# A change to a kernel

A Trainium2 kernel in Tile for eight cores. Each change is traced through the code before it is run; then its result is given, and at the end why.

## The inputs

From the reference program:

~~~python
D_MODEL = 2048
BATCH = 1
SEQ = 512
DEPTH = 1
HEAD_DIM = 64
ATT_WIDTH = 1024
RWKV_WIDTH = 1024
MIX_WIDTH = ATT_WIDTH + RWKV_WIDTH
N_ATT_HEADS = ATT_WIDTH // HEAD_DIM
N_RWKV_HEADS = RWKV_WIDTH // HEAD_DIM
DIL_PATTERNS = ((128, 1), (512, 4), (2048, 16))
ATT_BLOCK = 128
ROPE_THETA = 10000.0
DECAY_LORA = 64
AAA_LORA = 64
GATE_LORA = 160
NORM_EPS = 1e-5
LNX_EPS = 64e-5
SHIFT_WIDTH = 3 * RWKV_WIDTH + DECAY_LORA + AAA_LORA + GATE_LORA
IN_WIDTH = 4 * ATT_WIDTH + SHIFT_WIDTH + RWKV_WIDTH
kernel_name = 'hymba_rwkv7_dilated_attention_hybrid'
_first_inputs = setup_float32
_narrow_inputs = setup_float32
~~~

The reference program's inputs, by name, type and shape, before any split over the cores:

~~~text
x: bfloat16 [1, 512, 2048]
norm_g: bfloat16 [1, 2048]
w_in: bfloat16 [1, 2048, 8480]
shift_mu: bfloat16 [1, 3360]
w0: bfloat16 [1, 1024]
w2: bfloat16 [1, 64, 1024]
a0: bfloat16 [1, 1024]
a2: bfloat16 [1, 64, 1024]
g2: bfloat16 [1, 160, 1024]
k_k: bfloat16 [1, 1024]
k_a: bfloat16 [1, 1024]
r_k: bfloat16 [1, 16, 64]
lnx_g: bfloat16 [1, 1024]
lnx_b: bfloat16 [1, 1024]
w_out: bfloat16 [1, 2048, 2048]
final_g: bfloat16 [2048]
~~~

## The kernel

This version passes the check below. Parts that the changes do not touch are left out, as marked.

~~~python
import math
import ml_dtypes
import numpy as np
import concourse.bass as bass
from concourse import mybir
BF = mybir.dt.bfloat16
F32 = mybir.dt.float32
AF = mybir.ActivationFunctionType
ALU = mybir.AluOpType
AX = mybir.AxisListType
G8 = [list(range(8))]
EIGHT = ("core_a", "core_b", "hbm")
C = 64
NCH = 8
KAPPA = 0.5 * math.exp(-0.5)
def input_shard_spec():
    return {
# ... lines 18 to 21 left out
        "g2": (None, None, EIGHT),
# ... lines 23 to 28 left out
def _bf_consts():
    p = np.arange(128)
    h, s = p // 64, p % 64
    parts = {}
    parts["identc"] = 0.625 * np.eye(128)
    parts["stack"] = (s[:, None] == np.arange(64)[None, :]).astype(np.float32)
    rot = np.zeros((128, 128), np.float32)
    for m in range(128):
        if m % 64 < 32:
            rot[m + 32, m] = -1.0
        else:
            rot[m - 32, m] = 1.0
    parts["rotk"] = rot
# ... lines 42 to 48 stand in the diff
    parts["maskar"] = np.concatenate([ma, mr], axis=1)
    for lv in range(1, 7):
        b, hb = 2**lv, 2 ** (lv - 1)
        parts[f"lm{lv}"] = (
            same
            * ((s[:, None] // b) == (t[None, :] // b))
            * ((s[:, None] // hb) % 2 == 0)
            * ((t[None, :] // hb) % 2 == 1)
        )
    rel = p[:, None] + 384 - np.arange(512)[None, :]
    n = (
        ((rel >= 0) & (rel <= 128)).astype(np.float32)
# ... lines 61 to 63 left out
    parts["abias"] = np.where(n > 0, np.log(np.maximum(n, 1.0)) / 0.625, -1e30)
    return parts
def _f32_consts():
    p = np.arange(128)
    parts = {}
    inv = 10000.0 ** (-np.arange(0, 64, 2, dtype=np.float32) / 64.0)
    ang = np.arange(512, dtype=np.float32)[None, :] * inv[p % 32][:, None]
    parts["cos"] = np.cos(ang)
    parts["sin"] = np.sin(ang)
    return parts
def _pack(parts, dt):
    off, o = {}, 0
    for k, v in parts.items():
        off[k] = (o, v.shape[1])
        o += v.shape[1]
    return np.concatenate([np.asarray(v, np.float32) for v in parts.values()], axis=1).astype(dt), off
def kernel(tc, ins, outs):
    nc = tc.nc
    x = ins["x"][0]
    W = ins["w_in"][0]
    WO = ins["w_out"][0]
    out = outs[0][0]
# ... lines 86 to 91 stand in the diff
    from contextlib import ExitStack
    with ExitStack() as es:
        P = es.enter_context(tc.sbuf_pool(name="main", bufs=1))
        P2 = es.enter_context(tc.sbuf_pool(name="rot2", bufs=2))
        P4 = es.enter_context(tc.sbuf_pool(name="rot4", bufs=4))
        P3 = es.enter_context(tc.sbuf_pool(name="rot3", bufs=3))
        PWT = es.enter_context(tc.sbuf_pool(name="wts", bufs=3))
        PW = es.enter_context(tc.psum_pool(name="pwork", bufs=3))
        PA = es.enter_context(tc.psum_pool(name="patt", bufs=2))
        PP = es.enter_context(tc.psum_pool(name="pproj", bufs=2))
        PO = es.enter_context(tc.psum_pool(name="py", bufs=1))
        def wk(shape=(128, 512), dt=F32):
            return PW.tile(list(shape), dt, name="wk", tag="wk")
        def wa(shape=(128, 512), dt=F32):
            return PA.tile(list(shape), dt, name="wa", tag="wa")
        pid = nc.sync.partition_id()
        cb = P.tile([128, cb_np.shape[1]], BF, name="cb")
        cf = P.tile([128, cf_np.shape[1]], F32, name="cf")
        def cB(k):
            o, n = cbo[k]
            return cb[:, o : o + n]
        def cF(k):
            o, n = cfo[k]
# ... lines 115 to 121 stand in the diff
        nc.scalar.dma_start(out=gnrow[:], in_=ins["norm_g"][0].rearrange("(k p) -> k p", p=128))
        nc.scalar.dma_start(out=identf[:], in_=idf_d[:, :])
# ... lines 124 to 147 stand in the diff
        g2b = P.tile([128, 128], BF, name="g2b")
        nc.gpsimd.memset(w2p[:], 0.0)
        nc.gpsimd.memset(a2p[:], 0.0)
        nc.gpsimd.memset(g2b[:], 0.0)
        MU_R, MU_K, MU_V, MU_L, W0_, A0_, KK_, KA_, RK_, LG_, LB_ = 0, 1, 2, 3, 6, 7, 8, 9, 10, 11, 12
        nc.gpsimd.dma_start(
            out=vrow[0:3, :], in_=mu[0:3072].rearrange("(a n) -> a n", a=3)[:, bass.ds(pida * 128, 128)])
        nc.gpsimd.dma_start(out=vrow[3:5, :], in_=mu[3072:3328].rearrange("(a n) -> a n", a=2))
        nc.gpsimd.dma_start(out=vrow[5:6, :], in_=mu[3232:3360].rearrange("(a n) -> a n", a=1))
        for i, k_ in ((KK_, "k_k"), (W0_, "w0"), (A0_, "a0"), (KA_, "k_a"), (LG_, "lnx_g"), (LB_, "lnx_b")):
            nc.gpsimd.dma_start(out=vrow[i : i + 1, :], in_=ins[k_][:, :])
# ... lines 159 to 182 stand in the diff
        nc.vector.tensor_copy(out=gf[:], in_=ps_gn[:])
        ps_v = wk((128, 16))
        nc.tensor.matmul(ps_v[:, 0:13], lhsT=vrow[0:13, :], rhs=ident[0:13, 0:13], start=True, stop=True)
        vf = P.tile([128, 16], F32, name="vf")
        nc.scalar.activation(out=vf[:, 0:13], in_=ps_v[:, 0:13], func=AF.Copy)
        vd = P.tile([128, 16], F32, name="vd")
        nc.gpsimd.tensor_scalar(out=vd[:, 0:6], in0=vf[:, 0:6], scalar1=-1.0, scalar2=1.0, op0=ALU.mult, op1=ALU.add)
        nc.gpsimd.tensor_scalar(out=vd[:, 6:10], in0=vf[:, 6:10], scalar1=0.5, scalar2=None, op0=ALU.mult)
        nc.gpsimd.tensor_scalar(out=vd[:, 15:16], in0=vf[:, KA_ : KA_ + 1], scalar1=-0.5, scalar2=1.0, op0=ALU.mult, op1=ALU.add)
        mhalf = P.tile([128, 8], F32, name="mhalf")
        nc.gpsimd.memset(mhalf[:], -0.5)
        ones_f = P.tile([128, 512], BF, name="ones_f")
        nc.gpsimd.memset(ones_f[:], 1.0)
        AR = P.tile([128, NCH, 3, 128], BF, name="AR")
        Bbd = P.tile([128, NCH, 128], BF, name="Bbd")
        Kbd = P.tile([128, NCH, 128], BF, name="Kbd")
        Vbd = P.tile([128, NCH, 128], BF, name="Vbd")
        Ybd = P.tile([128, NCH, 128], BF, name="Ybd")
        kz = P.tile([128, 2, 512], BF, name="kz")
# ... lines 202 to 252 stand in the diff
        def fill(ns):
            done[0] += ns
            while done[0] > 0 and fillers:
                cost, fn = fillers.pop(0)
                fn()
                done[0] -= cost
        def proj_fill(w, after):
            box = []
# ... lines 261 to 303 stand in the diff
        sq = P4.tile([128, 512], BF, name="sq", tag="b4")
# ... lines 305 to 314 stand in the diff
            s_ = slice(h * 64, h * 64 + 64)
            nc.gpsimd.tensor_copy(out=Vbd[s_, :, h * 64 : h * 64 + 64], in_=v0[s_, :].rearrange("p (c t) -> p c t", c=NCH))
        ps_rb = wk()
        spread(rin[:], 8, ps_rb)
        kkn = P4.tile([128, 512], BF, name="kkn", tag="b4")
        nc.vector.scalar_tensor_tensor(out=kkn[:], in0=k0[:], scalar=vf[:, KK_ : KK_ + 1], in1=ps_rb[:], op0=ALU.mult, op1=ALU.mult)
# ... lines 321 to 333 stand in the diff
        box = {}
        def after_zr(ps):
            box["zz"] = silu2(ps, "zz")
        def gate():
            ps_g = wa()
            nc.tensor.matmul(ps_g[:], lhsT=g2a[:], rhs=lor(1), start=True, stop=False)
            nc.tensor.matmul(ps_g[:], lhsT=g2b[:], rhs=lor(2), start=False, stop=True)
            nc.vector.scalar_tensor_tensor(out=gz[:], in0=box["zz"][:], scalar=0.5, in1=ps_g[:], op0=ALU.mult, op1=ALU.mult)
        def bonus():
            rk = P4.tile([128, 512], BF, name="rk", tag="b4")
            nc.gpsimd.tensor_tensor(out=rk[:], in0=r0[:], in1=k1[:], op=ALU.mult)
            brk = P.tile([128, 128], BF, name="brk")
            nc.gpsimd.tensor_scalar(out=brk[:], in0=cB("bones"), scalar1=vf[:, RK_ : RK_ + 1], scalar2=None, op0=ALU.mult)
            ps_b = wa()
            nc.tensor.matmul(ps_b[:], lhsT=brk[:], rhs=rk[:], start=True, stop=True)
            nc.vector.tensor_tensor(out=bo[:], in0=ps_b[:], in1=v0[:], op=ALU.mult)
            nc.scalar.activation(out=bo[:], in_=bo[:], func=AF.Identity, bias=vf[:, LB_ : LB_ + 1])
        srs = [None, None]
        def ynorm_a(g):
            ysq = P2.tile([128, 4, 64], F32, name="ysq")
            nc.scalar.activation(out=ysq[:], in_=psY[g], func=AF.Square)
            rsd = P2.tile([128, 4], F32, name="rsd")
            nc.vector.tensor_reduce(out=rsd[:], in_=ysq[:], axis=AX.X, op=ALU.add)
            nc.vector.tensor_scalar(out=rsd[:], in0=rsd[:], scalar1=1.0 / 64, scalar2=64e-5, op0=ALU.mult, op1=ALU.add)
            nc.gpsimd.tensor_tensor(out=rsd[:], in0=rsd[:], in1=mhalf[:, 0:4], op=ALU.pow)
            gs = slice(4 * g, 4 * g + 4)
            nc.vector.tensor_copy(out=Ybd[0:64, gs, 0:64], in_=psY[g][0:64])
            nc.scalar.activation(out=Ybd[64:128, gs, 64:128], in_=psY[g][64:128], func=AF.Copy)
            srs[g] = P2.tile([128, 4, 64], BF, name="sr")
            nc.vector.tensor_tensor(
                out=srs[g][:], in0=cB("stack").unsqueeze(1).to_broadcast([128, 4, 64]), in1=rsd[:].unsqueeze(2).to_broadcast([128, 4, 64]), op=ALU.mult)
        def ynorm_b(g):
            ps = wk((128, 4, 64))
            for j in range(4):
                nc.tensor.matmul(ps[:, j, :], lhsT=Ybd[:, 4 * g + j, :], rhs=srs[g][:, j, :], start=True, stop=True)
            tt_ = P2.tile([128, 256], BF, name="yt")
            sl = slice(256 * g, 256 * g + 256)
            nc.vector.scalar_tensor_tensor(
                out=tt_[:], in0=ps[:].rearrange("p a b -> p (a b)"), scalar=vf[:, LG_ : LG_ + 1], in1=bo[:, sl], op0=ALU.mult, op1=ALU.add)
            nc.vector.tensor_tensor(out=mixr[:, sl], in0=tt_[:], in1=gz[:, sl], op=ALU.mult)
# ... lines 374 to 382 stand in the diff
            box["raw"] = raw
        def rope_b(writes):
            raw = box["raw"]
            pr = wa()
            nc.tensor.matmul(pr[:], lhsT=cB("rotk"), rhs=raw[:], start=True, stop=True)
            m1 = P3.tile([128, 512], F32, name="m1", tag="f32a")
            nc.gpsimd.tensor_tensor(out=m1[:], in0=raw[:], in1=cF("cos"), op=ALU.mult)
            m2 = P3.tile([128, 512], F32, name="m2", tag="f32a")
            nc.vector.tensor_tensor(out=m2[:], in0=pr[:], in1=cF("sin"), op=ALU.mult)
            for dst, s_ in writes:
                nc.gpsimd.tensor_tensor(out=dst, in0=m1[s_, :], in1=m2[s_, :], op=ALU.add)
        def va_part(t):
            if t == 0:
# ... lines 396 to 405 stand in the diff
        def qk(i, h):
            if not PT:
                PTT = P.tile([128, 2, 4, 512], BF, name="PTT", tag="L")
                PT.extend([PTT[:, 0], PTT[:, 1]])
            n = 128 * (i + 1)
            ps = wa()
            nc.tensor.matmul(ps[:, 0:n], lhsT=qT[:, i * 128 : (i + 1) * 128], rhs=kz[:, h, 0:n], start=True, stop=False)
            nc.tensor.matmul(ps[:, 0:n], lhsT=cB("identc"), rhs=cB("abias")[:, 384 - 128 * i : 512], start=False, stop=True)
            nm = P4.tile([128, 1], F32, name="nm")
            nc.vector.tensor_reduce(out=nm[:], in_=ps[:, 0:n], axis=AX.X, op=ALU.max, negate=True)
            pn = P4.tile([128, 512], BF, name="pn")
            den = P4.tile([128, 1], F32, name="den")
            nc.scalar.activation(out=pn[:, 0:n], in_=ps[:, 0:n], func=AF.Exp, bias=nm[:], accum_out=den[:])
            rden = P4.tile([128, 1], F32, name="rden")
            nc.vector.reciprocal(out=rden[:], in_=den[:])
            dg = P4.tile([128, 128], BF, name="dg")
            nc.scalar.activation(out=dg[:], in_=ident, func=AF.Copy, scale=rden[:])
            box["at", i, h] = pn, dg
        def tr(i, h):
            n = 128 * (i + 1)
            pn, dg = box["at", i, h]
            ps2 = PP.tile([128, 512], F32, name="ps2", tag="proj")
            for j in range(i + 1):
                nc.tensor.matmul(ps2[:, j * 128 : (j + 1) * 128], lhsT=pn[:, j * 128 : (j + 1) * 128], rhs=dg[:], start=True, stop=True)
            dst, src = PT[h][:, 0 : i + 1, i * 128 : (i + 1) * 128], ps2[:, 0:n].rearrange("p (j q) -> p j q", j=i + 1)
            nc.scalar.activation(out=dst, in_=src, func=AF.Copy)
        def pv(g):
            q0 = 256 * g
            ps_o = wa((128, 256))
            for h in range(2):
                for j in range(2 * g + 2):
                    c0 = max(q0, j * 128)
                    nc.tensor.matmul(
                        ps_o[h * 64 : h * 64 + 64, c0 - q0 : 256], lhsT=va[:, j, h * 64 : h * 64 + 64], rhs=PT[h][:, j, c0 : q0 + 256],
                        start=(j == 0), stop=(j == 2 * g + 1))
            nc.vector.scalar_tensor_tensor(
                out=mixa[:, q0 : q0 + 256], in0=ps_o[:], scalar=0.5, in1=box["zza"][:, q0 : q0 + 256], op0=ALU.mult, op1=ALU.mult)
            gather(mga[:, g], mixa[:, q0 : q0 + 256])
        def out_att(g):
            box["pso", g] = PP.tile([128, 2, 256], F32, name="pso", tag="proj")
            nc.tensor.matmul(box["pso", g][:], lhsT=ident, rhs=xres[:, 2 * g : 2 * g + 2, :], start=True, stop=False)
            for i in range(2):
                for R in range(8):
                    nc.tensor.matmul(box["pso", g][:, i, :], lhsT=mga[:, g, R, i * 128 : i * 128 + 128], rhs=wo[:, R, :], start=False, stop=False)
        def out_half(g):
            pso = box["pso", g]
            for i in range(2):
                for R in range(8):
                    nc.tensor.matmul(
                        pso[:, i, :], lhsT=mgr[:, g, R, i * 128 : i * 128 + 128], rhs=wo[:, 8 + R, :], start=False, stop=(R == 7 and i == 1))
            out_tile(2 * g)
            out_tile(2 * g + 1)
        def out_tile(t):
            g, i = t // 2, t % 2
            pso = box["pso", g]
            ob = P2.tile([128, 129], F32, name="ob")
            jk = P2.tile([128, 256], BF, name="jk")
            nc.scalar.activation(out=jk[:], in_=pso[:, i, :], func=AF.Square, accum_out=ob[:, 128:129])
            nc.vector.tensor_tensor(out=ob[:, 0:128].bitcast(BF), in0=pso[:, i, :], in1=fg[:], op=ALU.mult)
            og = xrt[:, t * 1032 : t * 1032 + 1032].rearrange("p (r f) -> p r f", r=8)
            gather(og, ob[:])
            rf = P2.tile([128, 1], F32, name="rf")
            nc.vector.tensor_reduce(out=rf[:], in_=og[:, :, 128:129].rearrange("p r j -> p j r"), axis=AX.X, op=ALU.add)
            nc.vector.tensor_scalar(out=rf[:], in0=rf[:], scalar1=1.0 / 2048, scalar2=1e-5, op0=ALU.mult, op1=ALU.add)
            nc.gpsimd.tensor_tensor(out=rf[:], in0=rf[:], in1=mhalf[:, 0:1], op=ALU.pow)
            oj = og[:, :, 0:128].bitcast(BF)
# ... lines 472 to 478 stand in the diff
        proj_fill(w_ka, lambda ps: (rope_b([(qT[:], slice(0, 128))]), rope_a(ps, 1.0)))
        fillers.append((262, lambda: rope_b([(kz[0:64, 0, :], slice(0, 64)), (kz[64:128, 1, :], slice(64, 128))])))
        zr_q_k, fillers = fillers, []
        order = [(i, h) for i in (3, 2, 1, 0) for h in range(2)]
        att = []
        for u in range(len(order) + 2):
            if u < len(order):
                att.append((131 * (order[u][0] + 1), lambda u=u: qk(*order[u])))
            if u >= 2:
                att.append((66 * (order[u - 2][0] + 1), lambda u=u: tr(*order[u - 2])))
        for t in range(4):
            fillers.append((1050, lambda t=t: va_part(t)))
        proj_fill(w_za, after_za)
        mixed = []
        while att or fillers:
# ... lines 494 to 509 stand in the diff
        mid = st[:, 0:512].rearrange("p (c t) -> p c t", c=NCH)[:, :, 32:33]
        dd = P.tile([128, NCH, C + 1], F32, name="dd", tag="A")
        for i, j in ((0, 64), (64, 65)):
            nc.vector.tensor_tensor(
                out=dd[:, :, i:j], in0=st[:, i : i + 512].rearrange("p (c t) -> p c t", c=NCH)[:, :, 0 : j - i] if i == 0 else
                st[:, 1:513].rearrange("p (c t) -> p c t", c=NCH)[:, :, 63:64],
                in1=mid.to_broadcast([128, NCH, j - i]), op=ALU.subtract)
        def as_c(t):
            return t[:].rearrange("p (c t) -> p c t", c=NCH)
# ... lines 519 to 521 left out
        nc.scalar.activation(out=as_c(Ek), in_=dd[:, :, 1:65], func=AF.Exp, scale=KAPPA)
        nc.scalar.activation(out=as_c(Ea), in_=dd[:, :, 0:64], func=AF.Exp, scale=-KAPPA)
        nc.scalar.activation(out=as_c(Er), in_=dd[:, :, 1:65], func=AF.Exp, scale=-KAPPA)
# ... lines 525 to 527 left out
        nc.scalar.activation(out=ff[:], in_=fd[:], func=AF.Exp, scale=-KAPPA)
        km = P4.tile([128, 512], BF, name="km", tag="b4")
        nc.vector.tensor_scalar(out=km[:], in0=tha[:], scalar1=vd[:, KA_ : KA_ + 1], scalar2=vd[:, 15:16], op0=ALU.mult, op1=ALU.add)
        k1 = P.tile([128, 512], BF, name="k1")
        nc.vector.tensor_tensor(out=k1[:], in0=k0[:], in1=km[:], op=ALU.mult)
        av = P4.tile([128, 512], BF, name="av", tag="b4")
        nc.vector.tensor_scalar(out=av[:], in0=tha[:], scalar1=0.5, scalar2=0.5, op0=ALU.mult, op1=ALU.add)
        bv_ = P4.tile([128, 512], BF, name="bv_", tag="b4")
        nc.vector.tensor_tensor(out=bv_[:], in0=kkn[:], in1=av[:], op=ALU.mult)
        def bdmul(dst, a, b):
            for h in range(2):
                s_ = slice(h * 64, h * 64 + 64)
                nc.vector.tensor_tensor(
                    out=dst(h), in0=a[s_, :].rearrange("p (c t) -> p c t", c=NCH),
                    in1=b[s_, :].rearrange("p (c t) -> p c t", c=NCH), op=ALU.mult)
# ... lines 543 to 547 left out
        LT = P.tile([128, NCH, 5, 128], BF, name="LT")
        identb = ident.unsqueeze(1).to_broadcast([128, 4, 128])
        maskb = cB("maskar").unsqueeze(1).to_broadcast([128, 2, 256])
        def chunk_mats(c2, src, o, act):
            ps = wk((128, 2, 256))
            for j in range(2):
                nc.tensor.matmul(ps[:, j, :], lhsT=src[:, c2 + j, :], rhs=AR[:, c2 + j, 0:2, :].rearrange("p a b -> p (a b)"), start=True, stop=True)
            if act:
                raw = P2.tile([128, 2, 256], BF, name="ltr")
                nc.scalar.activation(out=raw[:], in_=ps[:], func=AF.Copy)
                ps = raw
            nc.vector.tensor_tensor(out=LT[:, c2 : c2 + 2, o : o + 2, :].rearrange("p c a b -> p c (a b)"), in0=ps[:], in1=maskb, op=ALU.mult)
        def masked(lv, g, eng, nm):
            al = P2.tile([128, 4, 128], BF, name=nm)
            eng.tensor_tensor(out=al[:], in0=LT[:, 4 * g : 4 * g + 4, 0, :], in1=cB(f"lm{lv}").unsqueeze(1).to_broadcast([128, 4, 128]), op=ALU.mult)
# ... lines 563 to 566 left out
        def inv_init(g):
            al = masked(1, g, nc.vector, f"Xp{g}")
            TT[g] = P2.tile([128, 4, 128], BF, name=f"TT{g}")
            nc.vector.tensor_tensor(out=TT[g][:], in0=al[:], in1=identb, op=ALU.add)
            Al[1, g] = masked(2, g, nc.vector if g == 0 else nc.gpsimd, f"al{g}")
            ps = wk((128, 4, 128))
            for j in range(4):
                nc.tensor.matmul(ps[:, j, :], lhsT=TT[g][:, j, :], rhs=ident, start=True, stop=True)
            T[g] = P2.tile([128, 4, 128], BF, name=f"T{g}")
            nc.scalar.activation(out=T[g][:], in_=ps[:], func=AF.Copy)
        Xs = [None, None]
        def inv_x(lv, g):
            ps = wk((128, 4, 128))
            for j in range(4):
                nc.tensor.matmul(ps[:, j, :], lhsT=Al[lv, g][:, j, :], rhs=T[g][:, j, :], start=True, stop=True)
            Xs[g] = P2.tile([128, 4, 128], BF, name=f"Xp{g}")
            nc.vector.tensor_tensor(out=Xs[g][:], in0=ps[:], in1=identb, op=ALU.add)
            if lv < 5:
                Al[lv + 1, g] = masked(lv + 2, g, nc.vector if g == 0 else nc.gpsimd, f"al{g}")
        def inv_t(lv, g):
            if lv < 5:
                ps3 = wk((128, 4, 128))
                for j in range(4):
                    nc.tensor.matmul(ps3[:, j, :], lhsT=TT[g][:, j, :], rhs=Xs[g][:, j, :], start=True, stop=True)
                Tn = P2.tile([128, 4, 128], BF, name=f"T{g}")
                nc.scalar.activation(out=Tn[:], in_=ps3[:], func=AF.Copy)
                T[g] = Tn
            ps2 = wk((128, 4, 128))
            for j in range(4):
                nc.tensor.matmul(ps2[:, j, :], lhsT=Xs[g][:, j, :], rhs=TT[g][:, j, :], start=True, stop=True)
            TTn = P2.tile([128, 4, 128], BF, name=f"TT{g}")
            (nc.scalar.activation(out=TTn[:], in_=ps2[:], func=AF.Copy) if g == 0 else nc.vector.tensor_copy(out=TTn[:], in_=ps2[:]))
            TT[g] = TTn
        Anat = P.tile([128, NCH, 128], BF, name="Anat")
        Knat = P.tile([128, NCH, 128], BF, name="Knat")
        def natural(src, dst, sc, g):
            ps = wk((128, 4, 128), BF)
            for j in range(4):
                nc.tensor.transpose(out=ps[:, j, :], in_=src(4 * g + j), identity=ident)
            nc.scalar.activation(out=dst, in_=ps[:], func=AF.Copy, scale=sc)
        def nat_a(g):
            natural(lambda c: AR[:, c, 0, :], Anat[:, 4 * g : 4 * g + 4], -1.0, g)
        def nat_b(g):
            natural(lambda c: Bbd[:, c, :], LT[:, 4 * g : 4 * g + 4, 4, :], 1.0, g)
        def nat_k(g):
            natural(lambda c: Kbd[:, c, :], Knat[:, 4 * g : 4 * g + 4], 1.0, g)
# ... lines 613 to 620 left out
        Vs = P.tile([128, NCH, 64], BF, name="Vs")
        W1 = P.tile([128, NCH, 64], BF, name="W1")
        for lv in range(1, 6):
# ... lines 624 to 628 left out
            elif lv == 3:
                ps = wk((128, NCH, 64))
                for c in range(NCH):
                    nc.tensor.matmul(ps[:, c, :], lhsT=Vbd[:, c, :], rhs=cB("cstack"), start=True, stop=True)
                nc.scalar.activation(out=Vs[:], in_=ps[:], func=AF.Copy)
            elif lv == 4:
                ps = wk((128, NCH, 64))
                for c in range(NCH):
                    nc.tensor.matmul(ps[:, c, :], lhsT=LT[:, c, 2, :], rhs=Vs[:, c, :], start=True, stop=True)
                nc.scalar.activation(out=W1[:], in_=ps[:], func=AF.Copy)
# ... lines 639 to 644 left out
            elif lv == 3:
                nat_a(1)
            elif lv == 4:
                nat_k(0)
            inv_t(lv, 1)
        gate()
        bonus()
        nat_b(1)
        nat_k(1)
        U0s = P.tile([128, NCH, 64], BF, name="U0s")
        Pbd = P.tile([128, NCH, 128], BF, name="Pbd")
        MG = P.tile([128, NCH, 2, 128], BF, name="MG", tag="A")
        S = P.tile([128, NCH, 64], BF, name="S")
        psYt = PO.tile([128, NCH, 64], F32, name="psY")
        psY = [psYt[:, 0:4], psYt[:, 4:8]]
        def pu(g):
            gs = slice(4 * g, 4 * g + 4)
            ps = wk((128, 4, 128))
            for j in range(4):
                nc.tensor.matmul(ps[:, j, :], lhsT=TT[g][:, j, :], rhs=Anat[:, 4 * g + j, :], start=True, stop=True)
            nc.scalar.activation(out=Pbd[:, gs], in_=ps[:], func=AF.Copy)
            ps = wk((128, 4, 64))
            for j in range(4):
                nc.tensor.matmul(ps[:, j, :], lhsT=TT[g][:, j, :], rhs=W1[:, 4 * g + j, :], start=True, stop=True)
            nc.scalar.activation(out=U0s[:, gs], in_=ps[:], func=AF.Copy)
        def mg(c2):
            ps = wk((128, 2, 256))
            for j in range(2):
                nc.tensor.matmul(
                    ps[:, j, :].rearrange("p (a b) -> p a b", a=2), lhsT=Pbd[:, c2 + j, :], rhs=LT[:, c2 + j, 1:5:3, :],
                    start=(j == 0 or c2 % 4 == 0), stop=(c2 % 4 == 0))
            mo, ar = MG[:, c2 : c2 + 2].rearrange("p c a b -> p c (a b)"), AR[:, c2 : c2 + 2, 1:3, :].rearrange("p c a b -> p c (a b)")
            if c2 % 4 == 2:
                nc.tensor.matmul(ps[:], lhsT=ident, rhs=ar, start=False, stop=True)
                nc.scalar.activation(out=mo, in_=ps[:], func=AF.Copy)
            else:
                nc.vector.tensor_tensor(out=mo, in0=ps[:], in1=ar, op=ALU.add)
        def chain(c):
            psc = wk((128, 64))
            nc.tensor.matmul(psc[:], lhsT=LT[:, c, 4, :], rhs=U0s[:, c, :], start=True, stop=False)
            nc.tensor.matmul(psc[:], lhsT=Knat[:, c, :], rhs=Vs[:, c, :], start=False, stop=(c == 0))
            if c > 0:
                nc.tensor.matmul(psc[:], lhsT=MG[:, c, 1, :], rhs=S[:, c, :], start=False, stop=True)
            nc.vector.tensor_scalar(out=S[:, c + 1, :], in0=psc[:], scalar1=ff[:, c : c + 1], scalar2=None, op0=ALU.mult)
        def yout(c):
# ... lines 690 to 692 left out
            if c > 0:
                nc.tensor.matmul(py, lhsT=MG[:, c, 0, :], rhs=S[:, c, :], start=False, stop=True)
# ... lines 695 to 722 left out
~~~

## The check

Each version is built for the chip and then run in the instruction-level simulator with its race detector on. The run must end, and the outputs must be finite and agree with the reference within bounds. A version can fail by a data race, a semaphore race, a deadlock, NaN or inf, wrong values, a read of memory that it has not written, or a refusal by the build. The simulator fills memory that was never written with NaN and refuses most reads of bytes that still belong to an earlier tile. Tile gives a tile its slot at its first write; tiles of one tag take their slots in the order in which the code first writes them, while other ready work may be reordered; a deadlock over slots is found when the kernel is built. The race detector takes semaphore waits and drains, with what follows from them, as order. Queue order serves between TensorE's matmuls and transposes, except in the row-tile case below; on another engine it does not order a compute instruction's write after an earlier compute instruction's read, whatever the distance. It also counts as data races, when nothing orders them, two engines on one PSUM bank and 32-partition quadrant, reads included; two matmuls from different row tiles of one tiling mode into one bank and quadrant; and two Pool instructions in which different Q7 cores both read or both write the same 16 partitions, the cores being counted from each operand's start partition. A wait on an engine's compute instruction covers its earlier compute instructions. Most reads of SBUF or PSUM bytes last written under another tensor's name are refused, padding included.

## Change 1, to the kernel above

~~~diff
--- before.py
+++ after.py
@@ -42,7 +42,6 @@
     same = (h[:, None] == h[None, :]).astype(np.float32)
     parts["bones"] = same
     parts["cstack"] = parts["stack"] - 1.0 / 64
-    parts["hsel"] = (h[:, None] == np.arange(2)[None, :]).astype(np.float32)
     t = s
     ma = -1.0 * same * (s[:, None] < t[None, :])
     mr = same * (s[:, None] <= t[None, :])
@@ -86,6 +85,9 @@
     cb_np, cbo = _pack(_bf_consts(), ml_dtypes.bfloat16)
     cf_np, cfo = _pack(_f32_consts(), np.float32)
     idf_d = nc.inline_tensor(np.eye(128).astype(np.float32), name="idfconst")
+    pair_np = (np.arange(128)[:, None] // 2 == np.arange(128)[None, :] // 2).astype(np.float32)
+    pair_d = nc.inline_tensor(pair_np, name="pairconst")
+    mk_d = nc.inline_tensor(np.repeat((np.arange(8) > 0).astype(np.float32)[:, None], 128, axis=1), name="mkconst")
     id_d = nc.inline_tensor(np.eye(128).astype(ml_dtypes.bfloat16), name="idconst")
     cb_d = nc.inline_tensor(cb_np, name="cbconst")
     cf_d = nc.inline_tensor(cf_np, name="cfconst")
@@ -115,7 +117,15 @@
             return cf[:, o : o + n]
         identt = P.tile([128, 128], BF, name="identt")
         ident = identt[:]
+        xo = P.tile([128, 1024], BF, name="xo")
+        xp = P.tile([16, 128], BF, name="xp")
+        mk = P.tile([128, 1], F32, name="mk")
+        pairs = P.tile([128, 128], F32, name="pairs")
+        nc.sync.dma_start(out=xo[:], in_=x[bass.ds(pid * 64, 64), :].rearrange("t (h c) -> (t h) c", h=2))
+        nc.sync.dma_start(out=xp[:], in_=x[bass.ds((pid * 64 + 511) % 512, 1), :].rearrange("o (k p) -> (o k) p", p=128))
+        nc.sync.dma_start(out=mk[:], in_=mk_d[bass.ds(pid, 1), :].rearrange("o p -> p o"))
         nc.scalar.dma_start(out=ident, in_=id_d[:, :])
+        nc.scalar.dma_start(out=pairs[:], in_=pair_d[:, :])
         identf = P.tile([128, 128], F32, name="identf")
         gnrow = P.tile([16, 128], BF, name="gnrow")
         vrow = P.tile([16, 128], BF, name="vrow")
@@ -124,24 +134,19 @@
         pida = nc.gpsimd.partition_id()
         mu = ins["shift_mu"][0]
         xrt = P.tile([128, 8 * 512 + 32], F32, name="xr")
-        xr = xrt[:, 0:4096].bitcast(BF).rearrange("p (k t) -> p k t", k=16)
         xres = P.tile([128, 4, 256], BF, name="xres")
-        def load_x(p):
-            nc.sync.dma_start_transpose(out=xr[:, 4 * p : 4 * p + 4, :], in_=x[:, 512 * p : 512 * p + 512])
-        def load_w(base, n, nm, dyn=True, parts=1):
+        def load_w(base, n, nm, dyn=True, parts=2, after=None):
             t = PWT.tile([128, 16, n], BF, name=nm, tag="w") if dyn else P.tile([128, 16, n], BF, name=nm, tag="L")
+            if after is not None:
+                nc.vector.tensor_copy(out=t[0:1, 0:16:8, 0:1], in_=after)
             src = (W[:, bass.ds(pid * n + base, n)] if dyn else W[:, base : base + n]).rearrange("(k p) n -> p k n", p=128)
             st = 16 // parts
             for i in range(parts):
                 nc.sync.dma_start(out=t[:, i * st : i * st + st, :], in_=src[:, i * st : i * st + st, :])
             return t
         U0 = 4096
-        load_x(0)
+        w_lora = load_w(U0 + 3072, 288, "w_lora", dyn=False, parts=2)
         w_u_k = load_w(U0 + 1024, 128, "w_uk", parts=2)
-        load_x(1)
-        load_x(2)
-        load_x(3)
-        w_lora = load_w(U0 + 3072, 288, "w_lora", dyn=False, parts=2)
         w2p = P.tile([128, 128], BF, name="w2p")
         a2p = P.tile([128, 128], BF, name="a2p")
         g2a = P.tile([128, 128], BF, name="g2a")
@@ -159,24 +164,6 @@
         nc.gpsimd.dma_start(out=vrow[RK_ : RK_ + 1, :], in_=ins["r_k"].rearrange("o h c -> o (h c)"))
         nc.sync.dma_start(out=w2p[0:64, :], in_=ins["w2"][0])
         nc.sync.dma_start(out=a2p[64:128, :], in_=ins["a2"][0])
-        w_u_r = load_w(U0, 128, "w_ur")
-        nc.sync.dma_start(out=cb[:], in_=cb_d[:, :])
-        w_u_v = load_w(U0 + 2048, 128, "w_uv")
-        nc.sync.dma_start(out=cf[:], in_=cf_d[:, :])
-        nc.sync.dma_start(out=g2a[:], in_=ins["g2"][0][0:128, :])
-        nc.sync.dma_start(out=g2b[96:128, :], in_=ins["g2"][0][128:160, :])
-        w_zr = load_w(U0 + 3360, 128, "w_zr")
-        w_q = load_w(0, 128, "w_q")
-        w_ka = load_w(1024, 128, "w_ka")
-        w_va = load_w(2048, 128, "w_va")
-        w_za = load_w(3072, 128, "w_za")
-        wo = P.tile([128, 16, 256], BF, name="wo")
-        nc.sync.dma_start(out=xres[:], in_=x[:, bass.ds(pid * 256, 256)].rearrange("(i p) c -> p i c", p=128))
-        nc.sync.dma_start(out=wo[:], in_=WO[:, bass.ds(pid * 256, 256)].rearrange("(k p) n -> p k n", p=128))
-        fg = P.tile([128, 256], BF, name="fg")
-        nc.sync.dma_start(out=fg[:], in_=ins["final_g"][bass.ds(pid * 256, 256)].partition_broadcast(128))
-        pidp = nc.tensor.partition_id()
-        pidv = nc.vector.partition_id()
         ps_gn = wk((128, 16))
         nc.tensor.matmul(ps_gn[:], lhsT=gnrow[:], rhs=ident[0:16, 0:16], start=True, stop=True)
         gf = P.tile([128, 16], F32, name="gf")
@@ -202,51 +189,100 @@
         for tt_ in (AR, Bbd, Kbd, Vbd, Ybd, kz):
             nc.vector.memset(tt_[:], 0.0)
         nc.gpsimd.tensor_copy(out=AR[:, :, 2, :], in_=ident.unsqueeze(1).to_broadcast([128, NCH, 128]))
-        xT = P.tile([128, 16, 514], BF, name="xT")
-        nc.vector.memset(xT[:, :, 0:2], 0.0)
-        oneb = P.tile([128, 1], BF, name="oneb")
-        nc.gpsimd.memset(oneb[:], 1.0)
-        ps_c = wk((128, 4))
-        ps_k = PP.tile([128, 512], F32, name="proj", tag="proj")
-        for k in range(16):
-            nc.vector.tensor_scalar(out=xT[:, k, 2:514], in0=xr[:, k, :], scalar1=gf[:, k : k + 1], scalar2=None, op0=ALU.mult)
-            sx = P4.tile([128, 512], BF, name="sx", tag="b4")
-            if k % 4 == 3:
-                nc.vector.tensor_tensor(out=sx[:], in0=xr[:, k, :], in1=xr[:, k, :], op=ALU.mult)
-            else:
-                nc.scalar.activation(out=sx[:], in_=xr[:, k, :], func=AF.Square)
-            for t in range(4):
-                nc.tensor.matmul(
-                    ps_c[:, t : t + 1], lhsT=sx[:, t * 128 : t * 128 + 128], rhs=oneb[:], start=(k == 0 and t == 0), stop=(k == 15 and t == 3))
-            nc.tensor.matmul(ps_k[:], lhsT=w_u_k[:, k, :], rhs=xT[:, k, 2:514], start=(k == 0), stop=(k == 15))
-        rs4 = P.tile([128, 4], F32, name="rs4")
-        nc.vector.tensor_scalar(out=rs4[:], in0=ps_c[:], scalar1=1.0 / 2048, scalar2=1e-5, op0=ALU.mult, op1=ALU.add)
-        nc.gpsimd.tensor_tensor(out=rs4[:], in0=rs4[:], in1=mhalf[:, 0:4], op=ALU.pow)
+        hsel = P.tile([128, 2], BF, name="hsel")
+        nc.gpsimd.memset(hsel[:], 0.0)
+        nc.gpsimd.memset(hsel[0:64, 0:1], 1.0)
+        nc.gpsimd.memset(hsel[64:128, 1:2], 1.0)
+        ones16 = P.tile([16, 128], F32, name="ones16")
+        nc.gpsimd.memset(ones16[:], 1.0)
+        eps = P.tile([128, 1], F32, name="eps")
+        nc.gpsimd.memset(eps[:], 1e-5)
+        sxj = P.tile([128, 1024], BF, name="sxj")
+        ssx = P.tile([128, 1], F32, name="ssx")
+        spx = P.tile([16, 1], F32, name="spx")
+        spj = P.tile([16, 128], BF, name="spj")
+        nc.scalar.activation(out=sxj[:], in_=xo[:], func=AF.Square, accum_out=ssx[:])
+        nc.scalar.activation(out=spj[:], in_=xp[:], func=AF.Square, accum_out=spx[:])
+        ps_p = PP.tile([128, 16], F32, name="psp", tag="proj")
+        nc.tensor.matmul(ps_p[:], lhsT=xp[:], rhs=ident[0:16, 0:16], start=True, stop=True)
+        ps_s = wk((128, 2))
+        nc.tensor.matmul(ps_s[:, 0:1], lhsT=pairs[:], rhs=ssx[:], start=True, stop=True)
+        nc.tensor.matmul(ps_s[:, 1:2], lhsT=ones16[:], rhs=spx[:], start=True, stop=True)
+        rr = P.tile([128, 2], F32, name="rr")
+        nc.scalar.activation(out=rr[:], in_=ps_s[:], func=AF.Sqrt, scale=1.0 / 2048, bias=eps[:])
+        nc.vector.reciprocal(out=rr[:], in_=rr[:])
+        xs = P.tile([128, 1024], BF, name="xs")
+        ht = P.tile([128, 16, 64], BF, name="ht")
+        hl = P.tile([128, 16, 65], BF, name="hl")
+        xT = P.tile([128, 4, 8, 4, 64], BF, name="xT")
+        lg = P.tile([128, 8, 3, 64], BF, name="lg")
+        mga = P.tile([128, 2, 8, 256], BF, name="mga")
+        mgr = P.tile([128, 2, 8, 256], BF, name="mgr")
+        cc = es.enter_context(tc.collective(replica_groups=G8, shared_outs=[xT[:], lg[:], mga[:], mgr[:], xrt[:]], sems=13))
+        free_sems = list(cc.sems)
+        def gather(dst, src):
+            rv = free_sems.pop(0)
+            inc = cc.remote_dma_broadcast_einops(dst, src, remote_sem=rv, repeat="R p f -> S p R f")
+            cc.wait_inc(rv, inc, acquire=[dst])
+        for a in range(2):
+            nc.vector.tensor_scalar(out=xs[:, a * 512 : a * 512 + 512], in0=xo[:, a * 512 : a * 512 + 512], scalar1=rr[:, 0:1], scalar2=None, op0=ALU.mult)
+            ps_t = wk((128, 4, 128), BF)
+            for j in range(4):
+                nc.tensor.transpose(out=ps_t[:, j, :], in_=xs[:, a * 512 + j * 128 : a * 512 + j * 128 + 128], identity=ident)
+            for h in range(2):
+                q = 2 * h + a
+                nc.vector.tensor_tensor(
+                    out=ht[:, 4 * q : 4 * q + 4, :], in0=ps_t[:].rearrange("p k (t h) -> p k t h", h=2)[:, :, :, h],
+                    in1=gf[:, 4 * q : 4 * q + 4].unsqueeze(2).to_broadcast([128, 4, 64]), op=ALU.mult)
+                gather(xT[:, q].rearrange("p r k t -> p r (k t)"), ht[:, 4 * q : 4 * q + 4, :].rearrange("p k t -> p (k t)"))
+        nc.vector.tensor_tensor(out=rr[:, 1:2], in0=rr[:, 1:2], in1=mk[:], op=ALU.mult)
+        nc.vector.scalar_tensor_tensor(out=hl[:, :, 0], in0=ps_p[:], scalar=rr[:, 1:2], in1=gf[:], op0=ALU.mult, op1=ALU.mult)
+        nc.vector.tensor_copy(out=hl[:, :, 1:65], in_=ht[:])
         lo = P.tile([128, 3, 64], BF, name="lo")
         psl = PP.tile([128, 3, 65], F32, name="psl", tag="proj")
-        lq = P.tile([128, 3, 65], F32, name="lq")
         lt = P.tile([128, 3, 64], F32, name="lt")
         for b, c0 in ((0, 0), (1, 128), (2, 160)):
             for k in range(16):
-                nc.tensor.matmul(
-                    psl[:, b, :], lhsT=w_lora[:, k, c0 : c0 + 128], rhs=xT[:, k, bass.ds(pidp * 64 + 1, 65)], start=(k == 0), stop=(k == 15))
+                nc.tensor.matmul(psl[:, b, :], lhsT=w_lora[:, k, c0 : c0 + 128], rhs=hl[:, k, :], start=(k == 0), stop=(k == 15))
+        def bc3(t):
+            return t[:, MU_L : MU_L + 3].unsqueeze(2).to_broadcast([128, 3, 64])
+        lt2 = P.tile([128, 3, 64], F32, name="lt2")
+        nc.vector.tensor_tensor(out=lt[:], in0=psl[:, :, 1:65], in1=bc3(vd), op=ALU.mult)
+        nc.vector.tensor_tensor(out=lt2[:], in0=psl[:, :, 0:64], in1=bc3(vf), op=ALU.mult)
+        nc.vector.tensor_tensor(out=lt[:], in0=lt[:], in1=lt2[:], op=ALU.add)
+        nc.scalar.activation(out=lt2[:, 1:3, :], in_=lt[:, 1:3, :], func=AF.Tanh, scale=0.5)
+        nc.scalar.activation(out=lo[0:64, 0, :], in_=lt[0:64, 0, :], func=AF.Tanh)
+        nc.vector.tensor_copy(out=lo[64:128, 0, :], in_=lt[64:128, 0, :])
+        nc.vector.tensor_scalar(out=lo[:, 1:3, :], in0=lt2[:, 1:3, :], scalar1=0.5, scalar2=0.5, op0=ALU.mult, op1=ALU.add)
+        gather(lg[:].rearrange("p r a b -> p r (a b)"), lo[:].rearrange("p a b -> p (a b)"))
+        w_u_r = load_w(U0, 128, "w_ur", after=lo[0:1, 1:3, 0:1])
+        w_u_v = load_w(U0 + 2048, 128, "w_uv")
+        nc.sync.dma_start(out=g2a[:], in_=ins["g2"][0][0:128, :])
+        w_zr = load_w(U0 + 3360, 128, "w_zr")
+        nc.sync.dma_start(out=cb[:], in_=cb_d[:, :])
+        nc.sync.dma_start(out=g2b[96:128, :], in_=ins["g2"][0][128:160, :])
+        nc.sync.dma_start(out=cf[:], in_=cf_d[:, :])
+        w_q = load_w(0, 128, "w_q")
+        w_ka = load_w(1024, 128, "w_ka")
+        w_va = load_w(2048, 128, "w_va")
+        w_za = load_w(3072, 128, "w_za")
+        wo = P.tile([128, 16, 256], BF, name="wo")
+        nc.sync.dma_start(out=xres[:], in_=x[:, bass.ds(pid * 256, 256)].rearrange("(i p) c -> p i c", p=128))
+        nc.sync.dma_start(out=wo[:], in_=WO[:, bass.ds(pid * 256, 256)].rearrange("(k p) n -> p k n", p=128))
+        fg = P.tile([128, 256], BF, name="fg")
+        nc.sync.dma_start(out=fg[:], in_=ins["final_g"][bass.ds(pid * 256, 256)].partition_broadcast(128))
         def spread(src, m, dst_ps):
             rex = P2.tile([128, 512], F32, name="rex", tag="f32")
             nc.vector.tensor_copy(out=rex[:].rearrange("p (a b) -> p a b", b=512 // m), in_=src.unsqueeze(2).to_broadcast([128, m, 512 // m]))
             for t in range(4):
                 nc.tensor.matmul(dst_ps[:, t * 128 : (t + 1) * 128], lhsT=rex[:, t * 128 : (t + 1) * 128], rhs=identf[:], start=True, stop=True)
-        ps_rs = wk()
-        spread(rs4[:], 4, ps_rs)
-        rsb = P.tile([128, 514], F32, name="rsb")
-        nc.vector.memset(rsb[:, 0:2], 0.0)
-        nc.scalar.activation(out=rsb[:, 2:514], in_=ps_rs[:], func=AF.Copy)
-        rs_ = rsb[:, 2:514]
+        ks_all = [0, 1, 2, 3, 8, 9, 10, 11, 4, 5, 6, 7, 12, 13, 14, 15]
         def proj_part(ps, w, ks):
             for k in ks:
-                nc.tensor.matmul(ps[:], lhsT=w[:, k, :], rhs=xT[:, k, 2:514], start=(k == 0), stop=(k == 15))
+                nc.tensor.matmul(ps[:], lhsT=w[:, k, :], rhs=xT[:, k // 4, :, k % 4, :], start=(k == ks_all[0]), stop=(k == ks_all[15]))
         def proj(w):
             ps = PP.tile([128, 512], F32, name="proj", tag="proj")
-            proj_part(ps, w, range(16))
+            proj_part(ps, w, ks_all)
             return ps
         fillers = []
         done = [0.0]
@@ -261,43 +297,20 @@
             def part(q):
                 if q == 0:
                     box.append(PP.tile([128, 512], F32, name="proj", tag="proj"))
-                proj_part(box[0], w, range(4 * q, 4 * q + 4))
+                proj_part(box[0], w, ks_all[4 * q : 4 * q + 4])
                 if q == 3:
                     after(box[0])
             for q in range(4):
                 fillers.append((1050, lambda q=q: part(q)))
         def shifted(ps, i, nm):
-            pm = P2.tile([128, 514], F32, name="pm")
-            nc.gpsimd.memset(pm[:, 1:2], 0.0)
-            nc.vector.tensor_tensor(out=pm[:, 2:514], in0=ps[:], in1=rs_, op=ALU.mult)
             t1 = P2.tile([128, 512], F32, name="t1", tag="f32")
             o = P.tile([128, 512], BF, name=nm)
-            nc.scalar.activation(out=t1[:], in_=pm[:, 2:514], func=AF.Copy, scale=vd[:, i : i + 1])
+            nc.scalar.activation(out=t1[:], in_=ps[:], func=AF.Copy, scale=vd[:, i : i + 1])
+            nc.gpsimd.tensor_copy(out=o[:, 0:1], in_=t1[:, 0:1])
             nc.vector.scalar_tensor_tensor(
-                out=o[:], in0=pm[:, 1:513], scalar=vf[:, i : i + 1], in1=t1[:], op0=ALU.mult, op1=ALU.add)
+                out=o[:, 1:512], in0=ps[:, 0:511], scalar=vf[:, i : i + 1], in1=t1[:, 1:512], op0=ALU.mult, op1=ALU.add)
             return o
-        rso = rsb[:, bass.ds(pidv * 64 + 1, 65)]
-        def bc3(t):
-            return t[:, MU_L : MU_L + 3].unsqueeze(2).to_broadcast([128, 3, 64])
-        nc.vector.tensor_tensor(out=lq[:], in0=psl[:], in1=rso.unsqueeze(1).to_broadcast([128, 3, 65]), op=ALU.mult)
-        lt2 = P.tile([128, 3, 64], F32, name="lt2")
-        nc.vector.tensor_tensor(out=lt[:], in0=lq[:, :, 1:65], in1=bc3(vd), op=ALU.mult)
-        nc.vector.tensor_tensor(out=lt2[:], in0=lq[:, :, 0:64], in1=bc3(vf), op=ALU.mult)
-        nc.vector.tensor_tensor(out=lt[:], in0=lt[:], in1=lt2[:], op=ALU.add)
-        nc.scalar.activation(out=lt2[:, 1:3, :], in_=lt[:, 1:3, :], func=AF.Tanh, scale=0.5)
-        nc.scalar.activation(out=lo[0:64, 0, :], in_=lt[0:64, 0, :], func=AF.Tanh)
-        nc.vector.tensor_copy(out=lo[64:128, 0, :], in_=lt[64:128, 0, :])
-        nc.vector.tensor_scalar(out=lo[:, 1:3, :], in0=lt2[:, 1:3, :], scalar1=0.5, scalar2=0.5, op0=ALU.mult, op1=ALU.add)
-        lg = P.tile([128, 8, 3, 64], BF, name="lg")
-        mga = P.tile([128, 2, 8, 256], BF, name="mga")
-        mgr = P.tile([128, 2, 8, 256], BF, name="mgr")
-        cc = es.enter_context(tc.collective(replica_groups=G8, shared_outs=[lg[:], mga[:], mgr[:], xrt[:]], sems=9))
-        free_sems = list(cc.sems)
-        def gather(dst, src):
-            rv = free_sems.pop(0)
-            inc = cc.remote_dma_broadcast_einops(dst, src, remote_sem=rv, repeat="R p f -> S p R f")
-            cc.wait_inc(rv, inc, acquire=[dst])
-        gather(lg[:].rearrange("p r a b -> p r (a b)"), lo[:].rearrange("p a b -> p (a b)"))
+        ps_k = proj(w_u_k)
         k0 = shifted(ps_k, MU_K, "k0")
         ps_r = proj(w_u_r)
         r0 = shifted(ps_r, MU_R, "r0")
@@ -305,10 +318,20 @@
         nc.scalar.activation(out=sq[:], in_=k0[:], func=AF.Square, scale=vf[:, KK_ : KK_ + 1])
         ps_ss = wk((128, 4, 2))
         for t in range(4):
-            nc.tensor.matmul(ps_ss[:, t, :], lhsT=sq[:, t * 128 : (t + 1) * 128], rhs=cB("hsel"), start=True, stop=True)
+            nc.tensor.matmul(ps_ss[:, t, :], lhsT=sq[:, t * 128 : (t + 1) * 128], rhs=hsel[:], start=True, stop=True)
         rin = P.tile([128, 8], F32, name="rin")
         nc.vector.tensor_scalar(out=rin[:], in0=ps_ss[:].rearrange("p a b -> p (a b)"), scalar1=1e-24, scalar2=None, op0=ALU.max)
         nc.gpsimd.tensor_tensor(out=rin[:], in0=rin[:], in1=mhalf[:], op=ALU.pow)
+        def lor(b):
+            return lg[:, :, b, :]
+        ps_w = wk()
+        nc.tensor.matmul(ps_w[:], lhsT=w2p[:], rhs=lor(0), start=True, stop=True)
+        ps_a = wk()
+        nc.tensor.matmul(ps_a[:], lhsT=a2p[:], rhs=lor(0), start=True, stop=True)
+        thw = P2.tile([128, 512], F32, name="thw", tag="f32")
+        nc.scalar.activation(out=thw[:], in_=ps_w[:], func=AF.Tanh, scale=0.5, bias=vd[:, W0_ : W0_ + 1])
+        tha = P.tile([128, 512], BF, name="tha")
+        nc.scalar.activation(out=tha[:], in_=ps_a[:], func=AF.Tanh, scale=0.5, bias=vd[:, A0_ : A0_ + 1])
         ps_v = proj(w_u_v)
         v0 = shifted(ps_v, MU_V, "v0")
         for h in range(2):
@@ -321,13 +344,10 @@
         mixr = P.tile([128, 512], BF, name="mixr")
         mixa = P.tile([128, 512], BF, name="mixa")
         def silu2(ps, nm):
-            z = P3.tile([128, 512], F32, name="zf", tag="f32a")
-            nc.vector.tensor_tensor(out=z[:], in0=ps[:], in1=rs_, op=ALU.mult)
             thz = P3.tile([128, 512], F32, name="thz", tag="f32a")
-            nc.scalar.activation(out=thz[:], in_=z[:], func=AF.Tanh, scale=0.5)
+            nc.scalar.activation(out=thz[:], in_=ps[:], func=AF.Tanh, scale=0.5)
             zz = P.tile([128, 512], BF, name=nm)
-            nc.gpsimd.tensor_tensor(out=thz[:], in0=thz[:], in1=z[:], op=ALU.mult)
-            nc.gpsimd.tensor_tensor(out=zz[:], in0=thz[:], in1=z[:], op=ALU.add)
+            nc.vector.scalar_tensor_tensor(out=zz[:], in0=thz[:], scalar=1.0, in1=ps[:], op0=ALU.add, op1=ALU.mult)
             return zz
         gz = P.tile([128, 512], BF, name="gz")
         bo = P.tile([128, 512], BF, name="bo")
@@ -374,9 +394,6 @@
             gather(mgr[:, g], mixr[:, sl])
         qT = P.tile([128, 512], BF, name="qT")
         va = P.tile([128, 4, 128], BF, name="va")
-        def trig():
-            for nm in ("cos", "sin"):
-                nc.vector.tensor_tensor(out=cF(nm), in0=cF(nm), in1=rs_, op=ALU.mult)
         def rope_a(ps, sc):
             raw = P2.tile([128, 512], BF, name="raw")
             nc.scalar.activation(out=raw[:], in_=ps[:], func=AF.Copy, scale=sc)
@@ -396,10 +413,9 @@
                 box["va"] = PP.tile([128, 4, 128], F32, name="psva", tag="proj")
             ps_va = box["va"]
             for k in range(16):
-                nc.tensor.matmul(ps_va[:, t, :], lhsT=xT[:, k, 2 + t * 128 : 2 + (t + 1) * 128], rhs=w_va[:, k, :], start=(k == 0), stop=(k == 15))
+                nc.tensor.matmul(ps_va[:, t, :], lhsT=xT[:, k // 4, 2 * t : 2 * t + 2, k % 4, :], rhs=w_va[:, k, :], start=(k == 0), stop=(k == 15))
             if t == 3:
-                for u in range(4):
-                    nc.scalar.activation(out=va[:, u, :], in_=ps_va[:, u, :], func=AF.Copy, scale=rs4[:, u : u + 1])
+                nc.scalar.activation(out=va[:], in_=ps_va[:], func=AF.Copy)
         def after_za(ps):
             box["zza"] = silu2(ps, "zza")
         PT = []
@@ -472,7 +488,6 @@
             nc.vector.tensor_scalar(out=oj, in0=oj, scalar1=rf[:], scalar2=None, op0=ALU.mult)
             (nc.sync if i == 0 else nc.scalar).dma_start(out=out[t * 128 : t * 128 + 128, :].rearrange("p (r c) -> p r c", r=8), in_=oj)
         proj_fill(w_zr, after_zr)
-        fillers.append((0, trig))
         gates = [(512, gate), (262, bonus)]
         proj_fill(w_q, lambda ps: rope_a(ps, 0.125))
         fillers.append((0, lambda: None))
@@ -494,16 +509,6 @@
             mixed += fillers[:1] + att[:2]
             fillers, att = fillers[1:], att[2:]
         fillers = zr_q_k + mixed
-        def lor(b):
-            return lg[:, :, b, :]
-        ps_w = wk()
-        nc.tensor.matmul(ps_w[:], lhsT=w2p[:], rhs=lor(0), start=True, stop=True)
-        ps_a = wk()
-        nc.tensor.matmul(ps_a[:], lhsT=a2p[:], rhs=lor(0), start=True, stop=True)
-        thw = P2.tile([128, 512], F32, name="thw", tag="f32")
-        nc.scalar.activation(out=thw[:], in_=ps_w[:], func=AF.Tanh, scale=0.5, bias=vd[:, W0_ : W0_ + 1])
-        tha = P.tile([128, 512], BF, name="tha")
-        nc.scalar.activation(out=tha[:], in_=ps_a[:], func=AF.Tanh, scale=0.5, bias=vd[:, A0_ : A0_ + 1])
         st = P.tile([128, 513], F32, name="st")
         nc.gpsimd.memset(st[:, 0:1], 0.0)
         nc.vector.tensor_tensor_scan(out=st[:, 1:513], data0=ones_f[:], data1=thw[:], initial=0.0, op0=ALU.add, op1=ALU.add)
~~~

### Trace

1. Hunks in order.
 - `hsel` leaves `cb` (2 columns fewer).
 - Inline DRAM constants `pair_d` [128,128] and `mk_d` [8,128] arrive.
 - New tiles `xo`, `xp`, `mk`, `pairs` with DMAs.
 - `load_x` is removed. `load_w` gets `after` and `parts=2`; `w_lora` now precedes `w_u_k`.
 - The later weight, constant and residual loads move behind `lo`.
 - The norm is taken on 64 own tokens. `ht` is gathered into `xT` [128,4,8,4,64], and `hl` carries the previous token. The collective moves up with `sems=13`.
 - `proj_part` takes `ks_all`; `shifted`, `silu2`, `va_part` and the lora mix lose the row factor; `trig` goes.
 - `lor`, `ps_w`, `ps_a`, `thw`, `tha` move up.

2. Input slices. `xo` reads `x[bass.ds(pid * 64, 64), :]` as `(t h) c`, so partition 2t+h holds half h of token t. `xp` reads row (pid*64+511)%512: pid 0 gives 511, pid 1 gives 63, pid 7 gives 447, all in range. `mk_d` row pid is 0 for pid 0 and 1 elsewhere, so the wrapped row is masked. `xp` is [16,128] and `mk` [128,1]; both are written whole.

3. Norm. `accum_out=ssx[:]` gives 128 half-row sums, and `pairs` (p//2 equal) adds partitions 2t and 2t+1, placing the token sum on both. `ones16` adds the 16 sums in `spx` onto all 128 partitions. The two matmuls write columns 0 and 1 of `ps_s`. The second's `start=True` clears bits, not data, by the Trainium skill's PSUM page, and the first group is already complete. Then `Sqrt` of sum/2048+eps, `eps` from a memset, and `reciprocal`. The accumulators are F32. K=128 and K=16 are not two row tiles of one tiling mode. Closed.

4. Transposes. For a=0, j=0, `xs[:, 0:128]` becomes channels × (t h). The `[:, :, :, h]` view steps by two bf16 elements, and h=1 starts at byte 2. Does that read break PSUM rules? The Trainium skill's PSUM page allows reads at any multiple of the element size. Channel h*1024+a*512+j*128+c gives k=8h+4a+j=4q+j with q=2h+a, matching `gf[:, 4*q : 4*q + 4]` and `ht[:, 4*q : 4*q + 4, :]`. Last trip a=1, h=1: q=3, k=12..15. All of `ht` is written. The transpose output is BF like its input, in whole runs of 128.

5. Gathers. The destination `xT[:, q]` is p, r, (k t)=256; the source is [128,256]. Semaphore count: xT 4, lg 1, mga 2, mgr 2, output tiles 4, together 13, equal to `sems=13`. The old 9 was the same sum without xT. Each takes its own semaphore and `wait_inc(..., acquire=[dst])`. `ht` is never rewritten, so the sends have no later overwrite to meet. `xrt` loses its local transposed loads, and the DMA transposes that could have met remote writes are gone.

6. `hl`. Column 0 is `ps_p` × rr[:,1]·mk × gf. `ps_p` is xp transposed, [128,16], channel p of block k, as `gf`. Columns 1:65 come from `ht`. So `rhs=hl[:, k, :]` is 65 wide, all written. `psl[:, :, 1:65]` times (1-mu) plus `psl[:, :, 0:64]` times mu is the shift. `w_lora` slice 160+128=288 ends at the tile's edge.

7. `after`: `t[0:1, 0:16:8, 0:1]` is [1,2,1], as is `lo[0:1,1:3,0:1]`, both BF. It writes rows k=0 and k=8, one in each DMA part, so both DMAs wait for it. Can the sync queue close a cycle? `lo` needs `w_lora`, `xo`, `xp`, `mk` (sync, earlier), `ident`, `pairs`, `gnrow` (scalar) and `vrow` (gpsimd); none stands behind `w_u_r`. `cb` now comes behind `w_zr`; does anything before the release of `w_u_k` read it? `hsel` is a tile of its own and `spread` uses `identf`. No.

8. Slots of tag "w" (3): w_uk 0, w_ur 1, w_uv 2, w_zr waits for `ps_k`, w_q for `ps_r`, w_ka for `ps_v`, w_va for the zr projection. `ps_k` needs `w_u_k` and xT, whose gathers precede. `cb`, `cf`, `g2a`, `g2b` stand in front of `w_q`, so the work ahead of the fillers finds them. `xres`, `wo` and `fg` are last and are read in `out_att` or behind it, after the fillers of w_za. No cycle.

9. Tag "proj" (2 banks): `psp` 0, `psl` 1, `ps_k` 0 after `hl` column 0 has read `psp`, `ps_r` 1 after the lora mix, `ps_v` 0 after k0. Tag "f32" (2): t1(k0), t1(r0), `thw`, t1(v0), `rex`. `thw` is held until the scan, while t1(v0) is released by v0, which gives `rex` a slot. Tag "wk": `ps_w` and `ps_a` are read by ACT at once with `vd` ready. Closed.

10. `proj_part`: `ks_all` is a permutation of 0..15; start at k=0, stop at k=15, its first and last entries. `proj_fill` cuts it in fours: q=1 gives 8..11, q=3 gives 12..15. `xT[:, k // 4, :, k % 4, :]` is [128,8,64]=512 in token order. `va_part` t=3 takes ranks 6 and 7, i.e. tokens 384..511.

11. `shifted`: `o[:, 0:1]` from Pool, `o[:, 1:512]` from DVE, disjoint bytes. Token 0 has zero predecessor, so t1 alone is right. ACT and DVE both read `ps`, but DVE needs t1 from that ACT read, so the bank accesses are ordered. `silu2`: (tanh+1)·ps equals the old sum; one PSUM input; again ordered by `thz`. `va`, `cos`, `sin` correctly lose the row factor since `xT` is normalised.

12. `hsel` on Pool: `memset(hsel[:])`, then `hsel[0:64, 0:1]`, then `hsel[64:128, 1:2]`. The last starts at partition 64, so its cores are 0..3 there, while the first memset used 4..7. Do different cores write the same 16 partitions unordered? Bytes overlap in column 1, a write after write within one tile. The dependency is tracked from access history; the same kind of core change occurs in `rope_b`, where Pool writes `m1[:]` and then reads `m1[64:128]`, though that is a read after write. If the same-engine write pair gets a wait, this closes; if only queue order, it is a race. The tracking covers WAW as well as RAW, with waits emitted where the engine has not observed the tick, which favours closure, with some doubt left.

13. Space: new tiles add about 11.5 KiB (`xo`, `sxj`, `xs`, `ht` 2 KiB each, `hl` 2080 bytes, `pairs`, `ones16` and small ones), and `rsb`, two `pm`, `lq` give back about 6.8 KiB. The net is under 5 KiB; the total cannot be formed because some tiles are in lines left out.

14. Weighing: indices, counts, slots and the shift all close. The riskiest new access is the third `hsel` memset, closed by the tracked overlap with `memset(hsel[:], 0.0)`; a data race there is the main alternative, and space a minor one. The forecast is a pass.

Verdict before the run: it passes the check (chance of passing: 69 in 100).

### Result

The version was refused by the build.

~~~text
AssertionError: matmul: the stationary operand (lhsT) lowers to [[8192, 128], [256, 2], [1, 64]], which must be a [K, M] pattern with exactly one free dimension (got 3 dims including the partition dim); slice or rearrange lhsT so its free dims merge (the compiler back end: "RHS AP can only have one free dimension")
~~~

## Why change 1 failed

Another version passed the same check. Against the failing version (the hunks that bear on the fault; 5 others are left out):

~~~diff
--- before.py
+++ after.py
@@ -408,14 +408,13 @@
             nc.vector.tensor_tensor(out=m2[:], in0=pr[:], in1=cF("sin"), op=ALU.mult)
             for dst, s_ in writes:
                 nc.gpsimd.tensor_tensor(out=dst, in0=m1[s_, :], in1=m2[s_, :], op=ALU.add)
-        def va_part(t):
-            if t == 0:
-                box["va"] = PP.tile([128, 4, 128], F32, name="psva", tag="proj")
-            ps_va = box["va"]
-            for k in range(16):
-                nc.tensor.matmul(ps_va[:, t, :], lhsT=xT[:, k // 4, 2 * t : 2 * t + 2, k % 4, :], rhs=w_va[:, k, :], start=(k == 0), stop=(k == 15))
-            if t == 3:
-                nc.scalar.activation(out=va[:], in_=ps_va[:], func=AF.Copy)
+        def after_va(ps):
+            raw = P2.tile([128, 512], BF, name="raw")
+            nc.scalar.activation(out=raw[:], in_=ps[:], func=AF.Copy)
+            ps_va = wa((128, 4, 128), BF)
+            for t in range(4):
+                nc.tensor.transpose(out=ps_va[:, t, :], in_=raw[:, t * 128 : t * 128 + 128], identity=ident)
+            nc.scalar.activation(out=va[:], in_=ps_va[:], func=AF.Copy)
         def after_za(ps):
             box["zza"] = silu2(ps, "zza")
         PT = []
@@ -501,8 +500,7 @@
                 att.append((131 * (order[u][0] + 1), lambda u=u: qk(*order[u])))
             if u >= 2:
                 att.append((66 * (order[u - 2][0] + 1), lambda u=u: tr(*order[u - 2])))
-        for t in range(4):
-            fillers.append((1050, lambda t=t: va_part(t)))
+        proj_fill(w_va, after_va)
         proj_fill(w_za, after_za)
         mixed = []
         while att or fillers:
~~~

The build refused the `va_part` matmul. Change 1 reshaped `xT` to `[128, 4, 8, 4, 64]` and rewrote its stationary operand as `lhsT=xT[:, k // 4, 2 * t : 2 * t + 2, k % 4, :]`.

One partition holds 4·8·4·64 = 8192 elements, which is the partition step. The slice takes 2 ranks, stepping 4·64 = 256, and 64 tokens, stepping 1. The two free dimensions merge only if the outer step equals 64; it is 256. So the operand lowers to `[[8192, 128], [256, 2], [1, 64]]`, exactly as in the message. The rule, that the stationary operand has exactly one free dimension, comes from the message. The former `xT[:, k, 2 + t * 128 : 2 + (t + 1) * 128]` was one contiguous run of 128, which protected it.

A view with the same strides serves as `rhs` in `proj_part`: the message limits only `lhsT`, and no printed hunk of the passing version changes that line.

The repair cures it. `proj_fill(w_va, after_va)` puts `w[:, k, :]` in `lhsT` and `xT` in `rhs`, giving V with channels on partitions. `after_va` copies it to `raw` and transposes four contiguous 128-column blocks back to tokens on partitions.

On a chip. The build refuses this version, so no program exists and nothing reaches a chip.

The trace in hindsight. Step 10 went wrong. It checked `va_part` only for token order ("t=3 takes ranks 6 and 7, i.e. tokens 384..511") and treated the slice as one list of 128 columns. It never asked whether the operand was `lhsT` or `rhs`, nor whether the two free dimensions merge. The shape `[128, 4, 8, 4, 64]` was printed: 256 against 64 shows that they do not. The one-free-dimension rule is not printed in the Trainium skill's PSUM or TensorE pages, but every other `lhsT` among the printed lines has a single free dimension.

Step 13's giving-back sum holds: `rsb` and two `pm` are 2056 bytes each, `lq` 780, together 6948 bytes, about 6.8 KiB. Its additions omit nothing large, but the net, near 4.7 KiB, was no proof of fit.

Step 12's doubt about `hsel` was not tested by this version, since the build refused it; no printed hunk of the passing version changes those memsets. Step 14 named the wrong riskiest access: the one that failed was the `va_part` operand, not the third `hsel` memset.

To carry over. When a change re-lays out a tile that some matmul uses as `lhsT`, write that slice as [step, count] pairs and check that its free dimensions merge into one; a strided two-level view that serves as `rhs` is refused as the stationary operand.
